# A change to a kernel

A Trainium2 kernel in raw Bass. Each change is traced through the code before it is run; then its result is given, and at the end why.

## The inputs

From the reference program:

~~~python
D_MODEL = 1024
BATCH = 1
SEQ = 512
DEPTH = 1
DEC_BATCH = 8
DEC_SEQ = 8
PAST_LEN = 4096
PAGE_SIZE = 128
N_META = 16
NORM_EPS = 1e-6
CONV_A_DIM = D_MODEL
CONV_A_W = 3
SSD_INNER = 2 * D_MODEL
SSD_HEADDIM = 64
SSD_HEADS = SSD_INNER // SSD_HEADDIM
SSD_STATE = 128
SSD_GROUPS = 4
SSD_HPG = SSD_HEADS // SSD_GROUPS
SSD_CONV_W = 4
SSD_CONV_DIM = SSD_INNER + 2 * SSD_GROUPS * SSD_STATE
SSD_CHUNK = 128
IN_DIM = 3 * CONV_A_DIM + SSD_INNER + SSD_CONV_DIM + SSD_HEADS + 2 * D_MODEL
PEER_HEADS = 8
N_KEYS = 128
N_EXPERTS = N_KEYS * N_KEYS
PEER_TOPK = 16
PEER_QDIM = 256
PEER_HALF = PEER_QDIM // 2
PEER_BLOCK = 256
kernel_name = 'hybrid_shortconv_ssd_peer_step'
_drawn_inputs = setup_inputs
def setup_inputs(seed: int = 0) -> dict:
    key = jax.random.key(seed)
    ks = jax.random.split(key, 32)
    f32 = jnp.float32
    nrm = lambda k, shape, scale: jax.random.normal(k, shape, f32) * scale
    dt_init = jnp.exp(jax.random.uniform(ks[10], (DEPTH, SSD_HEADS), f32, math.log(1e-3), math.log(1e-1)))
    return {
        'x_prompt': nrm(ks[0], (BATCH, SEQ, D_MODEL), 1.0),
        'x_sample': nrm(ks[1], (DEC_BATCH, DEC_SEQ, D_MODEL), 1.0),
        'state_conv_a': nrm(ks[2], (DEPTH, DEC_BATCH, CONV_A_W - 1, CONV_A_DIM), 1.0),
        'state_conv_ssd': nrm(ks[3], (DEPTH, DEC_BATCH, SSD_CONV_W - 1, SSD_CONV_DIM), 1.0),
        'state_ssm': nrm(ks[4], (DEPTH, DEC_BATCH, SSD_HEADS, SSD_HEADDIM, SSD_STATE), 0.1),
        'meta_tokens': nrm(ks[5], (N_META, D_MODEL), 1.0),
        'norm_mix_w': 1.0 + nrm(ks[6], (DEPTH, D_MODEL), 0.02),
        'w_in': nrm(ks[7], (DEPTH, D_MODEL, IN_DIM), D_MODEL ** -0.5),
        'conv_a_w': nrm(ks[8], (DEPTH, CONV_A_W, CONV_A_DIM), CONV_A_W ** -0.5),
        'w_a_out': nrm(ks[9], (DEPTH, CONV_A_DIM, D_MODEL), CONV_A_DIM ** -0.5),
        'ssd_conv_w': nrm(ks[11], (DEPTH, SSD_CONV_W, SSD_CONV_DIM), SSD_CONV_W ** -0.5),
        'ssd_conv_b': nrm(ks[12], (DEPTH, SSD_CONV_DIM), 0.01),
        'ssd_dt_bias': dt_init + jnp.log(-jnp.expm1(-dt_init)),
        'ssd_a_log': jnp.log(jax.random.uniform(ks[13], (DEPTH, SSD_HEADS), f32, 1.0, 16.0)),
        'ssd_d': 1.0 + nrm(ks[14], (DEPTH, SSD_HEADS), 0.1),
        'ssd_norm_w': 1.0 + nrm(ks[15], (DEPTH, SSD_INNER), 0.02),
        'w_ssd_out': nrm(ks[16], (DEPTH, SSD_INNER, D_MODEL), SSD_INNER ** -0.5),
        'w_o': nrm(ks[17], (DEPTH, D_MODEL, D_MODEL), D_MODEL ** -0.5),
        'norm_ffn_w': 1.0 + nrm(ks[18], (DEPTH, D_MODEL), 0.02),
        'peer_w_q': nrm(ks[19], (DEPTH, D_MODEL, PEER_HEADS * PEER_QDIM), D_MODEL ** -0.5),
        'peer_sub_keys': nrm(ks[20], (DEPTH, PEER_HEADS, 2, N_KEYS, PEER_HALF), PEER_HALF ** -0.5),
        'peer_u': nrm(ks[21], (DEPTH, N_EXPERTS, D_MODEL), D_MODEL ** -0.5),
        'peer_v': nrm(ks[22], (DEPTH, N_EXPERTS, D_MODEL), PEER_HEADS ** -0.5),
        'norm_final_w': 1.0 + nrm(ks[23], (D_MODEL,), 0.02),
    }
def setup_inputs(seed=0):
    import zlib
    import numpy as np
    out = dict(_drawn_inputs(seed))
    spreads = {}
    factors = {'ssd_conv_b': 3.666, 'ssd_norm_w': 8.775, 'norm_final_w': 24.361, 'norm_ffn_w': 12.853}
    for name, (base, spread) in spreads.items():
        noise = np.random.default_rng([zlib.crc32(name.encode()), seed]).standard_normal(out[name].shape)
        drawn = base * np.exp(spread * noise) if base else spread * noise
        out[name] = __import__('jax').numpy.asarray(drawn.astype(out[name].dtype))
    for name, factor in factors.items():
        out[name] = (out[name] * factor).astype(out[name].dtype)
    return out
~~~

## The kernel

This version passes the check below. Parts that the changes do not touch are left out, as marked.

~~~python
from contextlib import ExitStack
import concourse.bass as bass
from concourse import mybir
ALU = mybir.AluOpType
ACT = mybir.ActivationFunctionType
AX = mybir.AxisListType
F32 = mybir.dt.float32
F32R = mybir.dt.float32r
BF16 = mybir.dt.bfloat16
U32 = mybir.dt.uint32
P = 128
D = 1024
KT = D // P
N_META, SEQ = 16, 512
DEC_B, DEC_L = 8, 8
TP = N_META + SEQ
TS = DEC_B * DEC_L
T = TP + TS
HF = T // 2
HP = TP - HF
TK = T - N_META
# ... lines 22 to 24 left out
GROUPS, HPG = 4, 8
GW = HPG * HEADDIM
XT = 2 * D // P
CT = XT + 2 * GROUPS
HA, HS = 2, 3
LA = HA + TP + DEC_B * (HA + DEC_L)
LS = HS + TP + DEC_B * (HS + DEC_L)
# ... lines 32 to 56 stand in the diff
U_DT = 0
U_PRE = U_DT + N_DT
U_XBC = U_PRE + N_PRE
U_PARK = U_XBC + N_XBC
U_GA = U_PARK + N_PARK - N_PRE
# ... lines 62 to 65 left out
U_PEER = U_WQ + N_WQ
UNITS = U_PEER + 2 * NKEYS
PARKED = [*range(U_PRE, U_XBC), *range(U_PARK, U_GA)]
L_WO = U_SO + KT
L_SHIFT = U_WO - L_WO
TURN0 = 4
RAW = 4
# ... lines 73 to 96 stand in the diff
    end = nc.sbuf_usable_end
    with ExitStack() as ctx:
        def at(name, off, shape, dt=F32):
            n = 4
            for s in shape[1:]:
                n *= s
            assert base + off + n <= end, (name, off + n, end - base)
            return nc.alloc_sbuf_tensor_at(name, shape, dt, offset=base + off)
        def sem(name):
            return ctx.enter_context(nc.semaphore(name))
        TW = 4 * T
        LSB, LAB = ((4 * w + 31) // 32 * 32 for w in (LS, LA))
        def stack(start):
            pos = [start]
            def put(name, shape, dt=F32):
                n = 4
                for s in shape[1:]:
                    n *= s
                r = at(name, pos[0], shape, dt)
# ... lines 116 to 119 left out
        ident = const("ident", [P, P])
# ... lines 121 to 124 left out
        iota = const("iota", [P, P])
# ... lines 126 to 135 left out
        R_HT = pos[0]
        R_RING = R_HT + 2 * KT * TW
        R_XS = R_RING + (RAW + 4) * 4 * D
        R1 = R_XS + XT * TW
        R_TMP = R1 + 2 * KT * TW
        R_X = R_TMP + 18400
# ... lines 142 to 146 left out
        g_hi = at("g_hi", R_HT, [P, KT, TK], F32R)
        g_lo = at("g_lo", R_HT + KT * TW, [P, KT, TK], F32R)
# ... lines 149 to 178 left out
        bTm = scr("bTm", [TS, DEC_B, P])
        cm = scr("cm", [P, DEC_B, TS + DEC_L])
# ... lines 181 to 184 left out
        stage = [scr(f"stage{i}", [P, T]) for i in range(2)]
        v_hi = at("v_hi", R1, [P, KT, T], F32R)
        v_lo = at("v_lo", R1 + KT * TW, [P, KT, T], F32R)
        line_a = at("line_a", R_TMP, [P, LA])
        cv_a = at("cv_a", R_TMP + LAB, [P, LA])
        v_f = [at(f"v_f{i}", R_TMP + 2 * LAB + i * TW, [P, T]) for i in range(2)]
        cxb = [at("cxb0", R_X + 4 * TW, [P, 3, T]), at("cxb1", R_X - 3 * TW, [P, 3, T])]
        ma = at("ma", R_MA, [P, KT, TK])
        sgb = at("sgb", R_X, [P, KT, TK])
        n_hi = at("n_hi", R_XS, [P, XT, T], F32R)
        zb = [at(f"zb{i}", R_X + 4 * i * TW, [P, 4, TK]) for i in range(2)]
        n_lo = at("n_lo", R_HT, [P, XT, T], F32R)
        sqg = [at(f"sqg{i}", R_HT + (XT - 4 + i) * TW, [P, TK]) for i in range(4)]
        mt = [at(f"mt{i}", R_TMP + i * TW, [P, TK]) for i in range(2)]
        q = at("q", R_XS, [P, 2 * PH, TK])
# ... lines 200 to 206 stand in the diff
        topf = tk("topf", [P, 2 * PH, TOPK])
        best = tk("best", [P, PH, TOPK])
        besti = tk("besti", [P, PH * TOPK], U32)
        bsel = tk("bsel", [P, 2, PH * TOPK], U32)
# ... lines 211 to 243 stand in the diff
        acck = [ps[:, 0:2, 0:HK], ps[:, 2:4, 0:HK]]
        ssp = ps[:, 4:6, 0:HF]
        inv = ps[:, 6:8, 0:HF]
        turned = ps[0:NQ, 7, 400:400 + NT]
        S3, S0, S1, S2 = (ps[:, 4 + i, :] for i in range(4))
# ... lines 249 to 255 stand in the diff
        s_whi = sem("weights_hi")
        s_w = sem("weights_split")
        s_unit = sem("unit_used")
        s_accf = [sem("acc0_read"), sem("acc1_read")]
        s_x = [sem(f"x_loaded{i}") for i in range(4)]
# ... lines 261 to 263 left out
        s_dc = sem("vector_chain")
# ... lines 265 to 324 left out
        s_pks = sem("picks_copied")
        s_oh = sem("one_hots_ready")
        s_gm = sem("gates_built")
        s_gt = sem("gates_copied")
        s_gs = sem("gates_stored")
# ... lines 330 to 334 left out
        s_gp = sem("sample_columns_ready")
        s_hr = sem("sample_rows_ready")
        s_eid = sem("expert_ids_ready")
        s_ug = [sem(f"rows_gathered{i}") for i in range(UG)]
        s_ud = sem("rows_read")
        s_act = sem("dots_activated")
        s_osb = sem("sample_outputs_copied")
        s_ot = sem("sample_outputs_turned")
        s_xs = sem("sample_outputs_added")
        s_pm = sem("expert_gated")
        s_phi = sem("expert_hi")
# ... lines 346 to 370 left out
        def _(sp_):
# ... lines 372 to 374 left out
            sp_.dma_start(hd[:, 0:2], heads).then_inc(s_in, 16)
# ... lines 376 to 379 left out
            def stream(n, r):
                sp_.wait_ge(s_w, n - RAW + 1)
                sp_.dma_start(raw[:, r, :], units[bass.ds(n, 1)].rearrange("a p k -> (a p) k")).then_inc(ld[r], 16)
# ... lines 383 to 389 left out
        def _(pool):
            chain = [0]
            def link(ins):
                chain[0] += 1
                ins.then_inc(s_pc, 1)
                pool.wait_ge(s_pc, chain[0])
# ... lines 396 to 426 left out
            with pool.Fori(1, U_PEER // RAW) as i:
# ... lines 428 to 431 left out
            def gather(j):
                if j >= UG:
                    pool.wait_ge(s_ud, j - UG + 1)
                table, k = (rows_u, j) if j < N_PICK else (rows_v, j - N_PICK)
                pool.indirect_dma_start(
                    out=ug[j % UG][:], out_offset=None, in_=table,
                    in_offset=bass.IndirectOffsetOnAxis(ap=eid[:, k:k + 1], axis=0)).then_inc(s_ug[j % UG], 16)
            for m in range(2 * NKEYS):
                n = U_PEER + m
                pool.wait_ge(s_ehi, m + 1)
# ... lines 442 to 448 stand in the diff
        @block.tensor
        def _(pe):
            mm = pe.matmul
            def unit(n, L, mov_hi, mov_lo, k0=0, start=True, stop=True, slot=None, par=None,
                     ks=(0, KT)):
                s = n % 2 if slot is None else slot
                par = L % 2 if par is None else par
                all_tokens = n is not None and n < U_GA and n not in PARKED[N_A:]
                a, w_ = (acc[par], HF) if all_tokens else (acck[par], HK)
                t0 = 0 if all_tokens or mov_hi.shape[2] == TK else N_META
                for k in range(*ks):
                    wh, wl = (w[:, s, k * P:(k + 1) * P] for w in (w_hi, w_lo))
                    for i, (w, m) in enumerate(((wh, mov_hi), (wh, mov_lo), (wl, mov_hi))):
                        for h in range(2):
                            last = mm(a[:, h, :], w, m[:, k0 + k, t0 + h * w_:t0 + (h + 1) * w_],
# ... lines 464 to 466 left out
            def part(n, k0, k1, mov=(h_hi, h_lo), L=None):
                L = n if L is None else L
# ... lines 469 to 527 left out
            for n in range(U_DT + 2, U_PARK + 1):
# ... lines 529 to 534 left out
                if 0 <= c < NC:
                    t0, w = CHUNKS[c]
                    pe.transpose(S0[0:w, 0:P], dq[:, t0:t0 + w], ident[:]).then_inc(s_dT, 1)
# ... lines 538 to 541 left out
            for c, (t0, n) in enumerate(CHUNKS):
                sample = c == NC - 1
                for g in range(GROUPS):
# ... lines 545 to 553 left out
                    if ys < 0:
# ... lines 555 to 560 left out
                        mm(S3, bT[0:n, :], xde[0:n, :], start=True, stop=True).then_inc(s_st, 1)
# ... lines 562 to 592 left out
                    if not sample:
                        mm(S3, bT[0:n, :], xde[0:n, :], start=True, stop=True).then_inc(s_st, 1)
# ... lines 595 to 648 left out
            two_tiles(U_WQ, U_WQ - L_SHIFT, (g_hi, g_lo), KT)
            for j in range(2, N_WQ):
                tile(U_WQ + j, U_WQ - L_SHIFT + j, g_hi, g_lo)
            pe.wait_ge(s_q, N_WQ)
            pe.wait_ge(s_key, 16)
            L0 = U_PEER - L_SHIFT
            def expert_unit(m, c, half, mov, t0):
                par = (L0 + c) % 2
                pe.wait_ge(s_w, U_PEER + 1 + m)
                pe.wait_ge(s_accf[par], half)
                hi, lo = e_hi[c], w_lo[:, (U_PEER + c) % 2, :]
                for k in range(KT):
                    for i, (w, x_) in enumerate(((hi, mov[0]), (hi, mov[1]), (lo, mov[0]))):
                        last = mm(accp[par], w[:, k * P:(k + 1) * P], x_[:, k, t0:t0 + ND],
                                  start=k == 0 and i == 0, stop=k == KT - 1 and i == 2)
                last.then_inc(s_unit, 1)
            def activations(m):
                expert_unit(m, m % HS_, (L0 + m) // 2, (g_hi, g_lo), 0)
            def scores(j):
                t0, heads = TT[j]
# ... lines 669 to 682 stand in the diff
                for m in range(M_TILE[j], M_TILE[j + 1]):
                    if m == M_TILE[j] + 2 and j + 1 < len(TT):
                        pe.wait_ge(s_scs, j + 1)
                        if j > 1:
                            pe.wait_ge(s_pks, j - 1)
                        scores(j + 1)
                    activations(m)
                if j:
# ... lines 691 to 698 stand in the diff
                if not first:
                    pe.wait_ge(s_gt, b)
                for j in range(TB):
                    last = mm(ps[:, 4 + j // 4, j % 4 * P:(j % 4 + 1) * P], oh_g[:, par, j, :], oh_2[:, par, j, :],
# ... lines 703 to 718 stand in the diff
                with pe.Fori(0, KT // HS_) as j:
                    pe.wait_ge(s_p, g * GI + GI)
                    for c in range(HS_):
                        expert_unit(g * KT + j * HS_ + (NKEYS + c), c, g * (KT // 2) + j * 2 + (L0 + NKEYS + c) // 2,
                                    (p_hi[par], p_lo[par]), 0)
            with pe.Fori(0, NG // 2 - 1) as i:
                for par in range(2):
# ... lines 726 to 733 stand in the diff
            added_squares(2 + GROUPS)
            turn(2 + GROUPS)
            spread_out(2 + GROUPS)
        @block.scalar
        def _(act):
            chain = [0]
            def link(ins):
                chain[0] += 1
                ins.then_inc(s_ac, 1)
                act.wait_ge(s_ac, chain[0])
            def square(i, src):
# ... lines 745 to 747 left out
                elif a < 0:
# ... lines 749 to 751 left out
                act.activation(squares_of(i), src, ACT.Square).then_inc(s_sq, 1)
            def deviation(r):
                act.wait_ge(s_vt, r + 1)
                nq = (TK if r else T) // NT
                act.activation(root[0:nq, 1, :], root[0:nq, 0, :], ACT.Sqrt).then_inc(s_std, 1)
            def hi_parts(r, out):
                for k in range(KT):
                    act.wait_ge(s_hf, r * KT + k + 1)
                    act.activation(out[:, k, :], hf[k % 2][:, 0:out.shape[2]], ACT.Copy).then_inc(s_hhi, 1)
# ... lines 761 to 790 left out
            for j in range(CT + 1):
                if j < CT:
# ... lines 793 to 803 left out
                    act.activation(ps_[2][1], ps_[2][0], ACT.Copy).then_inc(s_accf[n % 2], 1)
# ... lines 805 to 813 left out
                if 0 <= c < NC:
                    w = CHUNKS[c][1]
                    act.wait_ge(s_dT, c + 1)
                    act.activation(dqT[0:w, c, :], S0[0:w, 0:P], ACT.Copy).then_inc(s_dTs, 1)
# ... lines 818 to 882 left out
            for i in range(KT):
                act.wait_ge(s_vf, i + 1)
                act.activation(v_hi[:, i, :], v_f[i % 2][:], ACT.Copy).then_inc(s_vhi, 1)
# ... lines 886 to 908 left out
            for g in range(GROUPS):
                for j in range(4 * g, 4 * g + 4):
# ... lines 911 to 915 left out
                    act.activation(kept(n_hi[:, j, :]), hf[j % 2][:, 0:TK], ACT.Copy).then_inc(s_nhi, 1)
            for j in range(KT):
                act.wait_ge(s_mf, j + 1)
                act.activation(m_hi[:, j, :], ma[:, j, :], ACT.Copy).then_inc(s_mhi, 1)
# ... lines 920 to 927 left out
            def expert_hi(m, i=None, quads=1):
                n = U_PEER + m
                step = 0 if i is None else i * (4 * quads)
                act.wait_ge(ld[n % RAW], 16 * (n // RAW + 1) + (step * 4 if i is not None else 0))
                act.wait_ge(s_unit, n - HS_ + 1 + step)
                act.activation(e_hi[m % HS_], raw[:, n % RAW, :], ACT.Copy).then_inc(s_ehi, 1)
# ... lines 934 to 943 left out
            L0 = U_PEER - L_SHIFT
            def gelu(m, half, b, first=False):
                par = (L0 + b) % 2
                if not first:
                    act.wait_ge(s_as[b], half * 16)
                act.wait_ge(s_unit, U_PEER + 1 + m)
                act.activation(ge[b][:], accp[par], ACT.Gelu).then_inc(s_accf[par], 1)
                act.wait_ge(s_accf[par], (L0 + b) // 2 + 1 + half)
                act.dma_start(act_dram[bass.ds(m, 1)].rearrange("a p t -> (a p) t"), ge[b][:])\
                    .then_inc(s_as[b], 16)
            def activated(m):
                gelu(m, m // 2, m % 2, m < 2)
                expert_hi(m + HS_)
            def scores_out(j):
                nb = TT[j][1] // 2
# ... lines 959 to 961 left out
                act.activation(sc[:, 0:4 * nb].rearrange("p (a b) k -> p a (b k)", a=nb), ps[:, 4:4 + nb, :],
                               ACT.Copy).then_inc(s_scs, 1)
            scores_out(0)
            for j in range(len(TT)):
                m0, n = M_TILE[j], UT[j]
                heads = TT[j][1]
                for m in range(m0, m0 + n):
                    if m == m0 + n // 2 and j + 1 < len(TT):
                        scores_out(j + 1)
                    if m == m0 + 3 * n // 4 + 1:
                        act.wait_ge(s_be, j + 1)
                        act.activation(best[:, 0:heads], best[:, 0:heads], ACT.Exp).then_inc(s_bx, 1)
# ... lines 974 to 1009 stand in the diff
                act.dma_start(gbuf[:, hb].rearrange("p b i t -> p b (i t)"),
                              gate_dram[bass.ds(g * 2 + hb, 1)].rearrange("a p b i -> (a p) b i"))\
                    .then_inc(s_gl[hb], 16)
            def hi_part(g, u, par):
                act.wait_ge(s_pm, g * GI + u + 1)
                act.activation(p_hi[par][:, u, :], abuf[:, u // 4, u % 4, :], ACT.Copy).then_inc(s_phi, 1)
# ... lines 1016 to 1022 stand in the diff
                if 0 <= i < GI // 2:
                    for u in (2 * i, 2 * i + 1):
                        hi_part(0, u, 0)
                if i in (2, 4):
                    act.wait_ge(s_p, 2 * i)
                    load_half(1, i // 2 - 1)
            for b in range(2):
                act.wait_ge(s_as[b], 16 * NKEYS // 2)
            def group(g, par, load, i=None):
                g0 = par if i is not None else g
                for u in range(GI):
                    hi_part(g, u, par)
                    expert_hi(NKEYS + (g0 - 1) * GI + u + HS_, i, 4)
                    if load and u % 4 == 3:
                        act.wait_ge(s_p, g * GI + u + 1)
                        load_half(g + 1, u // 4)
            group(1, 1, True)
            with act.Fori(1, NG // 2 - 1) as i:
                group(i * 2, 0, True, i)
                group(i * 2 + 1, 1, True, i)
            act.wait_ge(s_ud, 2 * N_PICK)
            act.activation(osb[:].rearrange("p (a t) -> p a t", a=2), acc_rows, ACT.Copy).then_inc(s_osb, 1)
            group(NG - 2, 0, True)
            group(NG - 1, 1, False)
            for m in range(2 * NKEYS - HS_, 2 * NKEYS):
                expert_hi(m)
            act.wait_ge(s_xs, 1)
            for k in range(KT):
                act.wait_ge(s_x2, GI * (NG - 1) + k + 1)
                square(2 * KT + XT + k, kept(x[:, k, :]))
            deviation(2 + GROUPS)
            for k in range(KT):
# ... lines 1055 to 1060 left out
        def _(dve):
            chain = [0]
            def link(ins):
                chain[0] += 1
                ins.then_inc(s_dc, 1)
                dve.wait_ge(s_dc, chain[0])
            tt_, ts_, stt = dve.tensor_tensor, dve.tensor_scalar, dve.scalar_tensor_tensor
            def rsqrt(r, scale, ss_done, between=None):
                w_ = TK if r else T
# ... lines 1070 to 1085 left out
                tt_(spread[0:nq, 0:w_].rearrange("p (a b) -> p a b", a=NT),
                    ident[0:nq, 0:nq].unsqueeze(1).to_broadcast([nq, NT, nq]),
                    i.unsqueeze(2).to_broadcast([nq, NT, nq]), ALU.mult).then_inc(s_diag, 1)
# ... lines 1089 to 1159 left out
            def head_rows(s):
                t0, n = CHUNKS[s // GROUPS]
# ... lines 1162 to 1168 left out
            for c, (t0, n) in enumerate(CHUNKS):
                sample = c == NC - 1
                mask = smask[:].rearrange("p b r -> p (b r)") if sample else causal[0:n, 0:n]
                for g in range(GROUPS):
# ... lines 1173 to 1205 left out
                    tt_(wT[0:n, :, 0:n], seg[0:n, :, 0:n],
                        cbm[0:n, 0:n].unsqueeze(1).to_broadcast([n, HPG, n]), ALU.mult).then_inc(s_wT, 1)
# ... lines 1208 to 1212 left out
                    tt_(ysb[0:n, :], ysb[0:n, :], S1[0:n, :], ALU.add).then_inc(s_ysb, 1)
# ... lines 1214 to 1221 left out
                    else:
# ... lines 1223 to 1226 left out
                        tt_(st, st, S3, ALU.add).then_inc(s_state, 1)
# ... lines 1228 to 1232 left out
                    if sample:
                        for q_ in range(4):
                            pq = prev[:, (2 * g + q_ // 2) % 3, q_ % 2 * 2:q_ % 2 * 2 + 2, :]
                            dve.wait_ge(s_sst, 4 * g + q_ + 1)
                            tt_(pq, pq, pair_banks[q_ % 2], ALU.add).then_inc(s_snew, 1)
# ... lines 1238 to 1245 left out
            for i in range(KT):
# ... lines 1247 to 1250 left out
                C, X, B = (cxb[i % 2][:, a, :] for a in range(3))
# ... lines 1252 to 1295 left out
            for j in range(KT):
                L = U_SO + j
# ... lines 1298 to 1302 left out
                tt_(ma[:, j, :], ma[:, j, :], mt[j % 2][:], ALU.add).then_inc(s_mf, 1)
# ... lines 1304 to 1306 left out
            def add_squares(r, k):
                a = KT * (r - GROUPS - 1) + k
                dve.wait_ge(s_sq, KT + XT + a + 1)
                if k == 1:
                    tt_(sqa[:, 0:TK], squares_of(0)[:, 0:TK], squares_of(1)[:, 0:TK], ALU.add).then_inc(s_sqa, 2)
                else:
                    dve.wait_ge(s_sqa, a)
                    tt_(sqa[:, 0:TK], sqa[:, 0:TK], squares_of(k % 2)[:, 0:TK], ALU.add).then_inc(s_sqa, 1)
            for j in range(KT):
                L = L_WO + j
                dve.wait_ge(s_unit, U_WO + j + 1)
                xj = halves(kept(x[:, j, :]))
                link(tt_(xj, xj, acck[L % 2], ALU.add))
                dve.sem_inc(s_accf[L % 2], 1)
                dve.sem_inc(s_x1, 1)
                if j >= 2:
                    add_squares(1 + GROUPS, j - 1)
            add_squares(1 + GROUPS, KT - 1)
            rsqrt(1 + GROUPS, 1.0 / D, KT + XT + 1)
            dve.wait_ge(s_inv, 2 + GROUPS)
# ... lines 1327 to 1347 stand in the diff
            def row_dot(j):
                dve.wait_ge(s_ug[j % UG], 16 * (j // UG + 1))
                rows = ug[j % UG][:].rearrange("p (a t) -> p a t", a=2)
                dve.tensor_tensor_reduce(rows, rows, h_rows, 1.0, 0.0, ALU.mult, ALU.add, dots[:, j:j + 1])\
                    .then_inc(s_ud, 1)
            def row_sum(k):
                j = N_PICK + k
                dve.wait_ge(s_ug[j % UG], 16 * (j // UG + 1))
                rows = ug[j % UG][:].rearrange("p (a t) -> p a t", a=2)
                if k:
                    dve.wait_ge(s_ud, j)
                    stt(acc_rows, rows, coef[:, k:k + 1], acc_rows, ALU.mult, ALU.add).then_inc(s_ud, 1)
                else:
# ... lines 1361 to 1375 stand in the diff
                ts_(bsel[:, 0, 0:np_], besti[:, 0:np_], 4, None, ALU.logical_shift_right)
                ts_(bsel[:, 1, 0:np_], besti[:, 0:np_], 15, None, ALU.bitwise_and)
# ... lines 1378 to 1400 stand in the diff
                link(tt_(pick[:, 2, 0:np_].rearrange("p (h k) -> p h k", h=heads), best[:, 0:heads],
                         sm[:, 1, 0:heads].unsqueeze(2).to_broadcast([P, heads, TOPK]), ALU.mult))
                dve.sem_inc(s_pk, 1)
                if j == 0:
                    dve.tensor_copy(pick0[:], pick[:, 2, 0:np_])
                    link(stt(coef[:], pick[:, 0, 0:np_], float(NKEYS), pick[:, 1, 0:np_], ALU.mult, ALU.add))
# ... lines 1407 to 1425 stand in the diff
                if b + 1 < NB:
                    one_hots(b + 1, (b + 1) % 2)
                for d in dots_of(b):
                    row_dot(d)
            dve.wait_ge(s_act, 1)
            link(tt_(coef[:], dots[:], pick0[:], ALU.mult))
            dve.wait_ge(s_gt, NB)
            L0 = U_PEER - L_SHIFT + NKEYS
            def add_tile(g, u):
                p_ = (L0 + u) % 2
                dve.wait_ge(s_unit, g * KT + (U_PEER + NKEYS + u + 1))
                xu = x[:, u, N_META:N_META + ND]
                tt_(xu, xu, accp[p_], ALU.add).then_inc(s_x2, 1)
                dve.wait_ge(s_x2, g * KT + u + 1)
                dve.sem_inc(s_accf[p_], 1)
            for g in range(NG):
                par = g % 2
                for u in range(GI):
                    a = abuf[:, u // 4, u % 4, :]
# ... lines 1445 to 1455 stand in the diff
                        add_tile(g - 1, u)
# ... lines 1457 to 1463 stand in the diff
                    add_squares(2 + GROUPS, u - 1)
            add_squares(2 + GROUPS, KT - 1)
            rsqrt(2 + GROUPS, 1.0 / D, KT + XT + 2)
            dve.wait_ge(s_inv, 3 + GROUPS)
            for k in range(KT):
# ... lines 1469 to 1472 left out
def inputs_of(x_prompt, x_sample, state_conv_a, state_conv_ssd, state_ssm, meta_tokens, norm_mix_w, w_in,
# ... lines 1474 to 1476 left out
    A = lambda a: np.asarray(a)
    tokens = np.concatenate([A(meta_tokens), A(x_prompt)[0], A(x_sample).reshape(TS, D)], 0)
    xT = np.ascontiguousarray(tokens.reshape(T, KT, P).transpose(2, 1, 0))
    def tiles(w):
        return w.reshape(KT, P, -1, P).transpose(2, 1, 0, 3).reshape(-1, P, D)
    wi = A(w_in)[0]
    o = np.cumsum([0, D, D, D, 2 * D, CT * P, HEADS, D, D])
# ... lines 1484 to 1510 left out
    heads = np.ascontiguousarray(np.stack([A(ssd_dt_bias)[0], A(ssd_a_log)[0]], 1))
# ... lines 1512 to 1540 left out
~~~

## The check

Each version is built for the chip and then run in the instruction-level simulator with its race detector on. The run must end, and the outputs must be finite and agree with the reference within bounds. A version can fail by a data race, a semaphore race, a deadlock, NaN or inf, wrong values, a read of memory that it has not written, or a refusal by the build. The simulator fills memory that was never written with NaN and refuses most reads of bytes that still belong to an earlier tile.

## Change 1, to the kernel above

~~~diff
--- before.py
+++ after.py
@@ -32,25 +32,29 @@
 CHUNKS = [(0, N_META)] + [(N_META + P * c, P) for c in range(SEQ // P)] + [(TP, TS)]
 NC = len(CHUNKS)
 PH, NKEYS, TOPK = 8, 128, 16
-NS = TS
+NS = P
 ND = TK - NS
-TT = [(ND, PH // 2)] + [(t, PH) for t in range(0, ND, P)]
+HALF = P // 2
+TT = [(ND, PH)] + [(t, PH) for t in range(0, ND - HALF, P)] + [(ND - HALF, PH // 2)]
 TB = 16
 NB = ND // TB
+SB = 2 * TB
 GI = 8
 NG = NKEYS // GI
 LOWEST = -3.0e38
 NT = 8
 NQ = T // NT
-UT = [6, 12, 12, 12, 12]
+UT = [14, 16, 16, 16, 8]
 M_TILE = [sum(UT[:j]) for j in range(len(UT) + 1)]
 M_TOP = M_TILE[-1]
-M_GATE = M_TOP + 2 * NB
+UB = [2 if b % 4 else 1 for b in range(NB)]
+M_BLOCK = [M_TOP + sum(UB[:b]) for b in range(NB + 1)]
+M_GATE = M_BLOCK[-1]
 HS_ = 4
-UG = 4
-N_PICK = PH // 2 * TOPK
-N_DOT0 = 12
-V_AT = (0, 2, 4, 6, 7)
+UG = 6
+N_PICK = PH * TOPK
+DOTS_T = [0, 13, 13, 13, 5]
+DOTS_B = 3
 N_DT, N_XBC, N_A, N_Z, N_GB, N_GA, N_AO, N_SO, N_WO, N_WQ = 1, CT, 3 * KT, XT, KT, KT, KT, 2 * KT, KT, 2 * KT
 N_PARK = N_A + N_Z + N_GB
 N_PRE = 4
@@ -73,24 +77,23 @@
 COLS = dict(mix=0, ffn=8, fin=16, ca=24, cs=48, cb=144, sn=168, dd=184)
 NCOLS = 200
 def dots_of(b):
-    return range(N_DOT0 + 2 * b, min(N_DOT0 + 2 * b + 2, N_PICK))
-def sums_at(g, u):
-    if u not in V_AT:
-        return None
-    j = g * len(V_AT) + V_AT.index(u)
-    return j if j < N_PICK else None
+    d0 = sum(DOTS_T) + DOTS_B * b
+    return range(d0, N_PICK if b == NB - 1 else d0 + DOTS_B)
+def read_by():
+    at = []
+    for j, n in enumerate(DOTS_T):
+        at += [M_TILE[j] + (i + 1) * UT[j] // n for i in range(n)]
+    for b in range(NB):
+        at += [M_BLOCK[b] + UB[b]] * len(dots_of(b))
+    return at + [NKEYS - GI + k for k in range(N_PICK)]
 def gathers_after(m):
-    if m < M_TOP:
-        return range((m - 10) // 3, (m - 10) // 3 + UG) if m in (10, 22, 34, 46) else ()
-    if m < M_GATE - 10:
-        j = N_DOT0 + UG + m - M_TOP - 2
-        return (j,) if N_DOT0 + UG <= j < N_PICK + UG else ()
-    g, u = divmod(m - NKEYS + GI - 2, GI)
-    j = sums_at(g, u) if g >= 0 else None
-    return (j + N_PICK + UG,) if j is not None and j + UG < N_PICK else ()
+    if m == UT[0] + 1:
+        return range(UG)
+    return [j + UG for j, c in enumerate(READ_BY) if max(c + 2, UT[0] + 2) == m and j + UG < 2 * N_PICK]
+READ_BY = read_by()
 def trunk(nc, xT, units, keys, cols, heads, hist_a, hist_s, ssm_in, rows_u, rows_v,
           yT, new_a, new_s, ssm_p, ssm_s):
-    gate_dram = nc.dram_tensor("gate_scratch", [2 * NG, P, NB, GI // 2 * TB], F32).ap()
+    gate_dram = nc.dram_tensor("gate_scratch", [2 * NG, P, NB // 2, GI // 2 * SB], F32).ap()
     spill = nc.dram_tensor("parked_tiles", [N_PARK, P, T], F32).ap()
     act_dram = nc.dram_tensor("activation_scratch", [NKEYS, P, ND], F32).ap()
     base = ((nc.sbuf_base + 63) // 64) * 64
@@ -200,7 +203,6 @@
         tk, tpos = stack(R1)
         sc = tk("sc", [P, 2 * PH, NKEYS])
         cand = tk("cand", [P, PH, TOPK * TOPK])
-        cand2 = tk("cand2", [P, PH, TOPK * TOPK])
         key_sb = tk("key_sb", [P, 2 * PH, NKEYS])
         top = tk("top", [P, 2 * PH, TOPK])
         topi = tk("topi", [P, 2 * PH, TOPK], U32)
@@ -211,33 +213,31 @@
         bself = tk("bself", [P, 2, PH * TOPK])
         sm = tk("sm", [P, 2, PH])
         pick = tk("pick", [P, 3, PH * TOPK])
-        R_GT = R1 + 2 * GI * ND * 4
-        R_UG = R_GT + 4 * NKEYS * TB
-        assert tpos[0] <= R_UG and R_UG + 3 * 4 * D <= R_X
+        R_UG = R1 + 2 * 4 * NKEYS * SB
+        assert max(tpos[0], R1 + 2 * GI * ND * 4) <= R_UG and R_UG + (UG - 1) * 4 * D <= R_X
         late, lpos = stack(A_HIST)
         e_hi0 = late("e_hi0", [P, D], F32R)
-        eid = late("eid", [P, N_PICK], U32)
         pick0 = late("pick0", [P, N_PICK])
         dots = late("dots", [P, N_PICK])
         coef = late("coef", [P, N_PICK])
-        pairs = late("pairs", [P, NS])
         assert lpos[0] <= R_HT
         mid, mpos = stack(R_MA)
         pickT = mid("pickT", [P, 3, ND])
         ge = [mid(f"ge{i}", [P, ND]) for i in range(2)]
         e_hi1 = mid("e_hi1", [P, D], F32R)
-        ug = [at(f"ug{i}", R_UG + i * 4 * D, [P, D]) for i in range(UG - 1)] + [mid("ug3", [P, D])]
-        g_pair = at("g_pair", R_UG, [P, KT, 2, NS])
+        eid = mid("eid", [P, N_PICK], U32)
+        ug = [at(f"ug{i}", R_UG + i * 4 * D, [P, D]) for i in range(UG - 1)] + [mid(f"ug{UG - 1}", [P, D])]
+        g_sum = at("g_sum", R_UG, [P, KT, NS])
         osb = at("osb", R_UG, [P, D])
         e_hi = [e_hi0[:], e_hi1[:], w_hi[:, 1, :], w_hi[:, 0, :]]
         oh_g = at("oh_g", R_XS, [P, 2, TB, P])
         oh_2 = at("oh_2", R_XS + 8 * TB * P, [P, 2, TB, P])
-        gt = at("gt", R_GT, [P, NKEYS, TB])
+        gt = at("gt", R1, [P, 2, NKEYS, SB])
         p_hi = [at("p_hi0", R1, [P, GI, ND], F32R), at("p_hi1", R_HT, [P, GI, ND], F32R)]
         p_lo = [at("p_lo0", R1 + 4 * GI * ND, [P, GI, ND], F32R),
                 at("p_lo1", R_HT + 4 * GI * ND, [P, GI, ND], F32R)]
         abuf = at("abuf", R_XS, [P, 2, GI // 2, ND])
-        gbuf = at("gbuf", R_XS + 4 * GI * ND, [P, 2, NB, GI // 2, TB])
+        gbuf = at("gbuf", R_XS + 4 * GI * ND, [P, 2, NB // 2, GI // 2, SB])
         yo = [at(f"yo{i}", R_XS + i * TW, [P, TK]) for i in range(2)]
         ps = ctx.enter_context(nc.psum_tensor("ps", [P, 8, 512], F32))
         acc = [ps[:, 0:2, 0:HF], ps[:, 2:4, 0:HF]]
@@ -249,7 +249,7 @@
         accp = [ps[:, i, 0:ND] for i in range(2)]
         h_rows = ps[:, 2:4, :]
         acc_rows = ps[:, 4:6, :]
-        turned_rows = ps[:, 2, 0:KT * NS]
+        turned_rows = ps[:, 2:4, :].rearrange("p a (k t) -> p (a k) t", t=NS)
         pair_banks = [ps[:, 6:8, :], ps[:, 4:6, :]]
         ld = [sem(f"unit_loaded{i}") for i in range(RAW)]
         s_wbeg = sem("split_begun")
@@ -442,7 +442,7 @@
                 pool.wait_ge(s_unit, n - 1)
                 pool.tensor_tensor(w_lo[:, n % 2, :], raw[:, n % RAW, :], e_hi[m % HS_].bitcast(F32), ALU.subtract)\
                     .then_inc(s_w, 1)
-                if m == 10:
+                if m == UT[0] + 1:
                     pool.wait_ge(s_eid, 1)
                 for j in gathers_after(m):
                     gather(j)
@@ -669,14 +669,13 @@
                 for i in range(2 * PH):
                     r, p0, n = i, 0, P
                     if heads < PH:
-                        r, p0, n = i % (2 * heads), i // (2 * heads) * NS, NS
+                        r, p0, n = i % (2 * heads), i // (2 * heads) * HALF, HALF
                     last = mm(ps[p0:p0 + n, 4 + r // 4, r % 4 * P:(r % 4 + 1) * P], q[:, i, t0:t0 + n],
                               key_sb[:, i, :], start=True, stop=True)
                 last.then_inc(s_sc, 1)
             pe.wait_ge(s_gp, 1)
             for k in range(KT):
-                last = pe.transpose(h_rows[:, k // 4, k % 4 * P:(k % 4 + 1) * P],
-                                    g_pair[:, k].rearrange("p a t -> p (a t)"), ident[:])
+                last = pe.transpose(h_rows[:, k // 4, k % 4 * P:(k % 4 + 1) * P], g_sum[:, k], ident[:])
             last.then_inc(s_hr, 1)
             scores(0)
             for j in range(len(TT)):
@@ -691,8 +690,11 @@
                     if j + 1 < len(TT):
                         pe.wait_ge(s_scs, j + 2)
                     pe.wait_ge(s_pk, j + 1)
+                    parts = [slice(0, P)] if TT[j][1] == PH else [slice(0, HALF), slice(HALF, P)]
                     for i in range(3):
-                        last = pe.transpose(S0[:, i * P:(i + 1) * P], pick[:, i, :], ident[:])
+                        for p_ in parts:
+                            n = p_.stop - p_.start
+                            last = mm(S0[p_, i * P:i * P + n], pick[p_, i, 0:n], ident[p_, p_], start=True, stop=True)
                     last.then_inc(s_pkT, 1)
             def gates(b, par, first):
                 pe.wait_ge(s_oh, b + 1)
@@ -703,16 +705,10 @@
                               start=True, stop=True)
                 last.then_inc(s_gm, 1)
             pe.wait_ge(s_pks, len(TT) - 1)
-            for b in range(2):
-                gates(b, b, b == 0)
-                for c in range(2):
-                    activations(M_TOP + 2 * b + c)
-            with pe.Fori(1, NB // 2) as i:
-                for par in range(2):
-                    gates(i * 2 + par, par, False)
-                    for c in range(2 * par, 2 * par + 2):
-                        expert_unit(i * 4 + (M_TOP + c), (M_TOP + c) % HS_, i * 2 + (L0 + M_TOP + c) // 2,
-                                    (g_hi, g_lo), 0)
+            for b in range(NB):
+                gates(b, b % 2, b == 0)
+                for m in range(M_BLOCK[b], M_BLOCK[b + 1]):
+                    activations(m)
             for m in range(M_GATE, NKEYS):
                 activations(m)
             def outputs(g, par):
@@ -726,8 +722,7 @@
                     outputs(i * 2 + par, par)
             pe.wait_ge(s_osb, 1)
             for k in range(KT):
-                last = mm(turned_rows[:, k * NS:(k + 1) * NS], osb[:, k * P:(k + 1) * P], pairs[:],
-                          start=True, stop=True)
+                last = pe.transpose(turned_rows[:, k], osb[:, k * P:(k + 1) * P], ident[:])
             last.then_inc(s_ot, 1)
             for par in range(2):
                 outputs(NG - 2 + par, par)
@@ -974,36 +969,26 @@
                     activated(m)
                 if j:
                     act.wait_ge(s_pkT, j)
-                    act.activation(pickT[:, :, TT[j][0]:TT[j][0] + P],
-                                   S0[:, 0:3 * P].rearrange("p (a t) -> p a t", a=3), ACT.Copy).then_inc(s_pks, 1)
-            def gates_out(b, stored):
+                    n = P if heads == PH else HALF
+                    act.activation(pickT[:, :, TT[j][0]:TT[j][0] + n],
+                                   S0[:, 0:3 * P].rearrange("p (a t) -> p a t", a=3)[:, :, 0:n],
+                                   ACT.Copy).then_inc(s_pks, 1)
+            def gates_out(b):
+                B, part_ = b // 2, b % 2
                 act.wait_ge(s_gm, b + 1)
-                if stored is not None:
-                    act.wait_ge(s_gs, stored)
-                act.activation(gt[:].rearrange("p i t -> p t i"),
+                if B >= 2 and part_ == 0:
+                    act.wait_ge(s_gs, 16 * (B - 1))
+                act.activation(gt[:, B % 2, :, part_ * TB:(part_ + 1) * TB].rearrange("p i t -> p t i"),
                                ps[:, 4:8, :].rearrange("p a (t i) -> p (a t) i", i=P),
                                ACT.Copy).then_inc(s_gt, 1)
-                act.wait_ge(s_gt, b + 1)
-                act.dma_start(gate_dram[:, :, bass.ds(b, 1)].rearrange("g p a i -> p g (a i)"),
-                              gt[:].rearrange("p (g i) t -> p g (i t)", g=2 * NG)).then_inc(s_gs, 16)
-            for b in range(2):
-                gates_out(b, 16 * b if b else None)
-                for c in range(2):
-                    activated(M_TOP + 2 * b + c)
-            with act.Fori(1, NB // 2 - 2) as i:
-                for par in range(2):
-                    gates_out(i * 2 + par, i * 32 + par * 16)
-                    for c in range(2):
-                        m = M_TOP + 2 * par + c
-                        gelu(i * 4 + m, i * 2 + m // 2, c)
-                        expert_hi(m + HS_, i)
-            for b in range(NB - 4, NB):
-                gates_out(b, 16 * b)
-                if b == NB - 4:
-                    act.wait_ge(s_ud, N_PICK)
-                    act.activation(dots[:], dots[:], ACT.Gelu).then_inc(s_act, 1)
-                for c in range(2):
-                    activated(M_TOP + 2 * b + c)
+                if part_:
+                    act.wait_ge(s_gt, b + 1)
+                    act.dma_start(gate_dram[:, :, B].rearrange("g p a -> p g a"),
+                                  gt[:, B % 2].rearrange("p (g i) t -> p g (i t)", g=2 * NG)).then_inc(s_gs, 16)
+            for b in range(NB):
+                gates_out(b)
+                for m in range(M_BLOCK[b], M_BLOCK[b + 1]):
+                    activated(m)
             def load_half(g, hb):
                 act.dma_start(abuf[:, hb], act_dram[bass.ds(g * GI + hb * (GI // 2), GI // 2)]
                               .rearrange("m p t -> p m t")).then_inc(s_al[hb], 16)
@@ -1016,7 +1001,9 @@
             for m in range(M_GATE, NKEYS):
                 activated(m)
                 if m == M_GATE:
-                    act.wait_ge(s_gs, 16 * NB)
+                    act.wait_ge(s_ud, N_PICK)
+                    act.activation(dots[:], dots[:], ACT.Gelu).then_inc(s_act, 1)
+                    act.wait_ge(s_gs, 16 * (NB // 2))
                     for hb in range(2):
                         load_half(0, hb)
                 i = m - M_GATE - 4
@@ -1327,21 +1314,24 @@
             normed(1, "ffn", g_lo, g_hi)
             sample_cols = (g_hi[:, :, ND:].bitcast(F32), g_lo[:, :, ND:].bitcast(F32))
             dve.wait_ge(s_h, 2 * KT)
-            tt_(g_pair[:], *(a.unsqueeze(2).to_broadcast([P, KT, 2, NS]) for a in sample_cols), ALU.add)\
-                .then_inc(s_gp, 1)
+            tt_(g_sum[:], *sample_cols, ALU.add).then_inc(s_gp, 1)
             dve.wait_ge(s_out, 48)
-            tt_(pairs[:], ident[:, 0:NS], ident[:, NS:2 * NS], ALU.add)
-            def top16(vals, idx, src, rows):
+            def top16(vals, idx, src, rows, between):
                 for i in range(rows):
                     last = dve.max(vals[:, i, 0:8], src[:, i, :])
                 link(last)
+                between()
                 for i in range(rows):
+                    if 2 * i == rows:
+                        between()
                     dve.max_index(idx[:, i, 0:8], vals[:, i, 0:8], src[:, i, :])
                     last = dve.match_replace(src[:, i, :], vals[:, i, 0:8], src[:, i, :], LOWEST)
                 link(last)
+                between()
                 for i in range(rows):
                     last = dve.max(vals[:, i, 8:16], src[:, i, :])
                 link(last)
+                between()
                 for i in range(rows):
                     last = dve.max_index(idx[:, i, 8:16], vals[:, i, 8:16], src[:, i, :])
                 link(last)
@@ -1361,15 +1351,20 @@
                     ts_(acc_rows, rows, coef[:, 0:1], None, ALU.mult).then_inc(s_ud, 1)
             for j, (t0, heads) in enumerate(TT):
                 rows, np_ = 2 * heads, heads * TOPK
+                due = [*range(sum(DOTS_T[:j]), sum(DOTS_T[:j + 1]))]
+                def between():
+                    if due:
+                        row_dot(due.pop(0))
                 dve.wait_ge(s_scs, j + 1)
-                top16(top, topi, sc, rows)
+                top16(top, topi, sc, rows, between)
                 dve.sem_inc(s_scf, 1)
                 pair = top[:, 0:rows].rearrange("p (h i) k -> p h i k", i=2)
                 shape = [P, heads, TOPK, TOPK]
                 link(tt_(cand[:, 0:heads].rearrange("p h (j k) -> p h j k", j=TOPK),
                          pair[:, :, 0, :].unsqueeze(3).to_broadcast(shape),
                          pair[:, :, 1, :].unsqueeze(2).to_broadcast(shape), ALU.add))
-                top16(best, besti[:].rearrange("p (h k) -> p h k", h=PH), cand, heads)
+                between()
+                top16(best, besti[:].rearrange("p (h k) -> p h k", h=PH), cand, heads, between)
                 link(dve.tensor_copy(sm[:, 0, 0:heads], best[:, 0:heads, 0]))
                 tt_(best[:, 0:heads], best[:, 0:heads], sm[:, 0, 0:heads].unsqueeze(2).to_broadcast([P, heads, TOPK]),
                     ALU.subtract).then_inc(s_be, 1)
@@ -1378,23 +1373,16 @@
                 link(dve.tensor_copy(topf[:, 0:rows], topi[:, 0:rows]))
                 link(dve.tensor_copy(bself[:, :, 0:np_], bsel[:, :, 0:np_]))
                 keyf = topf[:, 0:rows].rearrange("p (h i) k -> p h i k", i=2)
-                for i, eq in enumerate((cand, cand2)):
-                    e3 = eq[:, 0:heads].rearrange("p h (k j) -> p (h k) j", j=TOPK)
-                    tt_(e3, bself[:, i, 0:np_].unsqueeze(2).to_broadcast([P, np_, TOPK]),
-                        iota[:, 0:TOPK].unsqueeze(1).to_broadcast([P, np_, TOPK]), ALU.is_equal)\
-                        .then_inc(s_dc, 1)
-                    chain[0] += 1
-                dve.wait_ge(s_dc, chain[0])
-                for i, eq in enumerate((cand, cand2)):
-                    e4 = eq[:, 0:heads].rearrange("p h (k j) -> p h k j", j=TOPK)
-                    tt_(e4, e4, keyf[:, :, i, :].unsqueeze(2).to_broadcast(shape), ALU.mult).then_inc(s_dc, 1)
-                    chain[0] += 1
-                dve.wait_ge(s_dc, chain[0])
                 if j > 1:
                     dve.wait_ge(s_pkT, j - 1)
-                for i, eq in enumerate((cand, cand2)):
-                    last = dve.tensor_reduce(pick[:, i, 0:np_],
-                                             eq[:, 0:heads].rearrange("p h (k j) -> p (h k) j", j=TOPK), AX.X, ALU.add)
+                e3 = cand[:, 0:heads].rearrange("p h (k j) -> p (h k) j", j=TOPK)
+                e4 = cand[:, 0:heads].rearrange("p h (k j) -> p h k j", j=TOPK)
+                for i in range(2):
+                    link(tt_(e3, bself[:, i, 0:np_].unsqueeze(2).to_broadcast([P, np_, TOPK]),
+                             iota[:, 0:TOPK].unsqueeze(1).to_broadcast([P, np_, TOPK]), ALU.is_equal))
+                    link(tt_(e4, e4, keyf[:, :, i, :].unsqueeze(2).to_broadcast(shape), ALU.mult))
+                    link(dve.tensor_reduce(pick[:, i, 0:np_], e3, AX.X, ALU.add))
+                    between()
                 dve.wait_ge(s_bx, j + 1)
                 link(dve.tensor_reduce(sm[:, 0, 0:heads], best[:, 0:heads], AX.X, ALU.add))
                 link(dve.reciprocal(sm[:, 1, 0:heads], sm[:, 0, 0:heads]))
@@ -1407,19 +1395,19 @@
                     dve.tensor_copy(eid[:], coef[:]).then_inc(s_eid, 1)
                     dve.wait_ge(s_hr, 1)
                     dve.wait_ge(s_eid, 1)
-                elif j < 4:
-                    for d in range(UG * (j - 1), UG * j):
-                        row_dot(d)
+                while due:
+                    between()
             def one_hots(b, par):
                 if b >= 2:
                     dve.wait_ge(s_gm, b - 1)
                 t0 = b * TB
-                tt_(oh_2[:, par], iota[:].unsqueeze(1).to_broadcast([P, TB, P]),
-                    pickT[:, 1, t0:t0 + TB].unsqueeze(2).to_broadcast([P, TB, P]), ALU.is_equal)
-                for j in range(TB):
-                    t = slice(t0 + j, t0 + j + 1)
-                    last = ts_(oh_g[:, par, j, :], iota[:], pickT[:, 0, t], pickT[:, 2, t], ALU.is_equal, ALU.mult)
-                last.then_inc(s_oh, 1)
+                across = iota[:].unsqueeze(1).to_broadcast([P, TB, P])
+                key_a, key_b, weight = (pickT[:, i, t0:t0 + TB].unsqueeze(2).to_broadcast([P, TB, P]) for i in range(3))
+                tt_(oh_g[:, par], across, key_a, ALU.is_equal).then_inc(s_dc, 1)
+                chain[0] += 1
+                tt_(oh_2[:, par], across, key_b, ALU.is_equal)
+                dve.wait_ge(s_dc, chain[0])
+                tt_(oh_g[:, par], oh_g[:, par], weight, ALU.mult).then_inc(s_oh, 1)
             dve.wait_ge(s_pks, len(TT) - 1)
             one_hots(0, 0)
             for b in range(NB):
@@ -1445,11 +1433,9 @@
                     if u % 4 == 0:
                         dve.wait_ge(s_al[u // 4], g * 16 + 16)
                         dve.wait_ge(s_gl[u // 4], g * 16 + 16)
-                    v = a.rearrange("p (n t) -> p n t", t=TB)
+                    row_sum(g * GI + u)
+                    v = a.rearrange("p (n t) -> p n t", t=SB)
                     tt_(v, v, gbuf[:, u // 4, :, u % 4, :], ALU.mult).then_inc(s_pm, 1)
-                    k = sums_at(g, u)
-                    if k is not None:
-                        row_sum(k)
                     dve.wait_ge(s_phi, g * GI + u + 1)
                     tt_(p_lo[par][:, u, :], a, p_hi[par][:, u, :].bitcast(F32), ALU.subtract).then_inc(s_p, 1)
                     if g:
@@ -1457,7 +1443,7 @@
                     if g == NG - 1 and u == 0:
                         dve.wait_ge(s_ot, 1)
                         xk = x[:, :, T - NS:]
-                        tt_(xk, xk, turned_rows.rearrange("p (k t) -> p k t", k=KT), ALU.add).then_inc(s_xs, 1)
+                        tt_(xk, xk, turned_rows, ALU.add).then_inc(s_xs, 1)
             for u in range(KT):
                 add_tile(NG - 1, u)
                 if u >= 2:
~~~

### Trace

1. The hunks in order.
 - Constants: NS=128, ND=448, HALF=64, NB=28, SB=32, UG=6, N_PICK=128. TT becomes (448,8),(0,8),(128,8),(256,8),(384,4).
 - `dots_of`, `read_by` and `gathers_after` give a new gather schedule; `gate_dram` becomes [32,128,14,128].
 - SBUF: `cand2` and `pairs` go, `eid` moves to the `mid` stack, `g_sum` replaces `g_pair`, `gt` becomes two slots at R1, `gbuf` is reshaped.
 - PSUM: `turned_rows` covers banks 2-3.
 - Pool waits `s_eid` at m=15.
 - PE: split scores, split pick transposes, unrolled gate blocks, `osb` transposed.
 - ACT: `gates_out` stores every second block on `s_gs`, and the dots' Gelu moves to m=119.
 - DVE: `between`, one candidate buffer, new one-hots, `row_sum` on every u, `s_xs` add over 128 columns.

2. Counts. M_TILE = 0,14,30,46,62,70. UB sums to 7·1+21·2=49, so M_GATE=119. DOTS_T sums to 44 and 28·3=84, giving 128 dots; `dots_of(27)` is 125..127. Sums have c=120+k, so gather j+6 falls at m=122+k, ending at m=243 for k=121. All fit below 256.

3. Space. The `tk` stack is 3·8192 + 3·1024 + 2·512 + 2·1024 + 64 + 1536 = 32320 bytes, against R_UG-R1 = 2·4·128·32 = 32768. `p_hi0` with `p_lo0` takes 28672. Five ug rows end at R1+53248, below R_X = R1+37888+18400 = R1+56288. The `late` stack goes from 5376 to 5632 bytes; A_HIST is in omitted lines, so that limit cannot be formed. The `mid` stack shrinks by 768.

4. Is the split transpose legal? `mm(S0[p_, ...], pick[p_, i, 0:n], ident[p_, p_])` for 64..127 has K=64 and M=64, with operands and output starting at partition 64. The Trainium skill's TensorE page ties tile position to those starts and allows 64. The two halves write different quadrants. ACT reads columns 0:64 of each third, the ones written. This is consistent.

5. Do early gathers stall? Pool issues 0..5 at m=15; READ_BY[0]=14+16//13=15, so gather 6 is at m=17 and waits `s_ud` 1. Gather 12 is at m=24. ACT stops for `s_be` 2 at m=27, when it has issued `expert_hi` up to 30. DVE has made about nine `between` calls before `s_be`, needing gather 8 at m=19, which Pool can reach. No cycle there. At m=119 ACT waits for 128 dots; gather 127 follows dot 121, c=115, so m=117. That also closes.

6. Is the single `cand` safe? Each pass does `link(tt_(e3...))`, `link(tt_(e4...))`, `link(dve.tensor_reduce(...))`, so the second `e3` write waits for the first reduction. One-hots: the weight multiply follows `dve.wait_ge(s_dc, chain[0])`. Each oh parity is protected by `s_gm` b-1. Sound.

7. Does `gt` at R1 collide with top-k buffers? DVE's last pick feeds PE, then `s_pkT`, then ACT's `s_pks` copy, all before `gates_out(0)`. Later `p_hi0` waits `act.wait_ge(s_gs, 16 * (NB // 2))`, which is 224 from 14 stores, an exact total.

8. Are the intermediate waits on `s_gs` exact? By hand:
 - b=0: B=0, no wait, slot 0 half 0.
 - b=1: slot 0 half 1, wait `s_gt` 2, store 0 issued, +16.
 - b=2: B=1, no `s_gs` wait, slot 1.
 - b=3: store 1 issued, +16.
 - b=4: B=2, `act.wait_ge(s_gs, 16 * (B - 1))` asks for 16 before overwriting slot 0.
 At b=4 both stores have been issued and no wait on `s_gs` stands between them. The attainable count is 32, and by the count alone 16 could come from store 0, store 1, or a mixture.

9. Could queue order rescue that? Both stores leave the ACT queue, but the Trainium skill's DMA page says completion is not FIFO per issuing engine, that two in-flight DMAs sharing a semaphore can pass a wait early, and asks for one semaphore per in-flight slot. Does another line order store 0? PE's `pe.wait_ge(s_gt, b)` concerns the PSUM copy, not the store. No printed wait on `s_gs` closes it. If nothing else orders store 0, slot 0 can be rewritten by `gates_out(4)` while store 0 still reads it. A middle trip, B=7, waits 96 with 7 stores issued (112 attainable); the last, B=13, waits 192 of 208. The removed code waited `16 * b` with exactly b stores issued, so its waits were exact.

10. The tail. `row_sum(g * GI + u)` now spreads 128 sums over all 16 groups, k=127 at g=15, u=7. ACT runs groups 2..13 in the Fori, then `act.wait_ge(s_ud, 2 * N_PICK)`, 256, before `group(NG - 2, 0, True)`. Can DVE reach 256? At g=14, u=0 it does sum 112, so `s_ud` is 128+113=241, then `dve.wait_ge(s_phi, g * GI + u + 1)` asks for 113. That comes from `hi_part(14, 0)`, behind ACT's wait. The old 64 sums, five per group, ended in group 12. This is a hang on every schedule. A second cycle sits at g=15, u=0, where `s_ot` depends on `osb`, hence on sum 127.

11. Remaining places. `turned_rows` merges banks 2-3 with uniform step 128; `h_rows` in those banks is last read by the dots, long before. `acc_rows` in banks 4-5 starts after `dve.wait_ge(s_gt, NB)`. `g_sum` occupies ug0 and is read before scores(0), hence before `eid` and gather 0. The gate store and `gbuf` shapes agree at 14·4·32.

12. Weighing. One fault stands and the `s_gs` wait is a suspected one; neither depends on data. The `s_gs` wait is met first, at block 4 of the gate phase: store 1 is always already issued and unordered with the wait, so if nothing else orders store 0 the ambiguity exists on every schedule. The hang comes only at group 14, much later. The forecast is that the detector reports the semaphore race at the `s_gs` wait; should that be tolerated, the run would stop in the deadlock.

Verdict before the run: it fails with a semaphore race (chance of passing: 2 in 100).

### Result

The version deadlocked.

~~~text
DeadlockException: Deadlock detected!
simulate(): machine quiescent with 44 timeline(s) still parked — deadlock:
  core 0 I-13605: parked on SemWait { wait: SyncWait { sync_type: semaphore, id: 109, ant_name: Some("acc1_read"), wait_mode: sem_ge_reg, wait_value: None, wait_reg: Some("PE_tmp_13574") }, receive_overhead_ns: 29 }
~~~

## Trying a fix

Step 10: with ACT held at `s_ud` 256, `add_tile(13, 0)` never runs, so PE's third tile of group 13 parks on `acc1_read` (L0=121). The copy, turn and `s_ot` wait must follow sum 127. The patch also makes the `s_gs` wait of steps 8 and 9 exact.

~~~diff
--- before.py
+++ after.py
@@ -721,10 +721,10 @@
                 for par in range(2):
                     outputs(i * 2 + par, par)
+            outputs(NG - 2, 0)
             pe.wait_ge(s_osb, 1)
             for k in range(KT):
                 last = pe.transpose(turned_rows[:, k], osb[:, k * P:(k + 1) * P], ident[:])
             last.then_inc(s_ot, 1)
-            for par in range(2):
-                outputs(NG - 2 + par, par)
+            outputs(NG - 1, 1)
             added_squares(2 + GROUPS)
             turn(2 + GROUPS)
@@ -977,6 +977,4 @@
                 B, part_ = b // 2, b % 2
                 act.wait_ge(s_gm, b + 1)
-                if B >= 2 and part_ == 0:
-                    act.wait_ge(s_gs, 16 * (B - 1))
                 act.activation(gt[:, B % 2, :, part_ * TB:(part_ + 1) * TB].rearrange("p i t -> p t i"),
                                ps[:, 4:8, :].rearrange("p a (t i) -> p (a t) i", i=P),
@@ -984,4 +982,6 @@
                 if part_:
                     act.wait_ge(s_gt, b + 1)
+                    if B:
+                        act.wait_ge(s_gs, 16 * B)
                     act.dma_start(gate_dram[:, :, B].rearrange("g p a -> p g a"),
                                   gt[:, B % 2].rearrange("p (g i) t -> p g (i t)", g=2 * NG)).then_inc(s_gs, 16)
@@ -1028,8 +1028,8 @@
                 group(i * 2, 0, True, i)
                 group(i * 2 + 1, 1, True, i)
+            group(NG - 2, 0, True)
+            group(NG - 1, 1, False)
             act.wait_ge(s_ud, 2 * N_PICK)
             act.activation(osb[:].rearrange("p (a t) -> p a t", a=2), acc_rows, ACT.Copy).then_inc(s_osb, 1)
-            group(NG - 2, 0, True)
-            group(NG - 1, 1, False)
             for m in range(2 * NKEYS - HS_, 2 * NKEYS):
                 expert_hi(m)
@@ -1441,5 +1441,5 @@
                     if g:
                         add_tile(g - 1, u)
-                    if g == NG - 1 and u == 0:
+                    if g == NG - 1 and u == GI - 1:
                         dve.wait_ge(s_ot, 1)
                         xk = x[:, :, T - NS:]
~~~

ACT's last `expert_hi` in group 15, m=251, needs unit 247, which `outputs(14)` now supplies before PE waits for `s_osb`. DVE waits for `s_ot` after sum 127, yet before the squares that need `s_xs`. Each gate store waits for all earlier ones, which also frees the slot reused next. No space or total changes. The risk is an ordering fault or wrong value that the deadlock hid, or a left-out use of `s_gs`; a pass is likely. Chance of passing: 82 in 100.

The patched version passed the check.

The run confirms the patched version as a whole; it was not run on a chip. The moved waits cure the deadlock. The change itself had already put the last sum at group 15, `u` 7, so the sample-output copy could no longer come before the last two groups. The `s_gs` hunks allow only one gate store in flight. `L0=121` rests on left-out lines 62 to 65, so it is only likely.

## Why change 1 failed

A wait may stand only where none of the increments that it needs depends, directly or through other engines, on an instruction behind it on the same engine. This is the arithmetic of the code. Before the change the last sum came in group 12, ahead of anything behind ACT's wait, so the copy and the turn could precede the last two groups, and the sample add could stand in group 15 at `u == 0`. A chip would hang too, since the Trainium skill's page on hangs lists unsatisfiable semaphore waits as a cause; that is not run.

The trace in hindsight. Step 10 reached the real cause. The error is in step 12, which forecast that the detector would report the `s_gs` wait first because, if nothing else orders store 0, "the ambiguity exists on every schedule"; step 9 had missed `gelu`'s wait. The run reported the later deadlock instead. The wait is likely sound: `gelu` at m=73 waits on `s_as[1]` for the activation store of m=71, which ACT issued behind store 0 on the same queue, and by the Trainium skill's DMA page each DMA engine's increment lands only after that engine's earlier writes. The detector reported nothing there.

Step 12 ranked the two findings by which is met first. Yet step 10 had shown the hang to be certain on every schedule, while the race at the `s_gs` wait was certain only if nothing else ordered store 0. That placed the deadlock, which was certain, above the semaphore race, which was not.

Step 10 was also incomplete: it named the `s_ot` cycle but not that PE's `pe.wait_ge(s_osb, 1)` stood before `outputs(14)`, whose results `add_tile(14, u)` needs. Moving ACT's wait alone would have left that cycle; the patched version moves PE's wait as well.

To carry over. When a change spreads work over later loop trips, recount each one-off wait for its total and check that the last increments do not depend on instructions behind that wait. Rank such a certain cycle above a shared-semaphore hazard that another wait, such as `gelu`'s on later DMAs of the same queue, may already close, and look for such a wait first.
